# A change to a kernel

A Trainium2 kernel in raw Bass. Each change is traced through the code before it is run; then its result is given, and at the end why.

## The inputs

From the reference program:

~~~python
D_MODEL = 1024
BATCH = 1
SEQ = 512
DEPTH = 1
HEAD_DIM = 64
FOX_HEADS = 8
SWA_Q_HEADS = 8
SWA_KV_HEADS = 2
SWA_GROUP = SWA_Q_HEADS // SWA_KV_HEADS
WINDOW = 128
Q_BLOCK = 128
ROPE_THETA = 10000.0
D_FF = -(-8 * D_MODEL // (3 * 256)) * 256
DEEPNORM_ALPHA = (2 * DEPTH) ** 0.25
DEEPNORM_BETA = (8 * DEPTH) ** -0.25
LN_EPS = 1e-5
FOX_W = FOX_HEADS * HEAD_DIM
SWA_QW = SWA_Q_HEADS * HEAD_DIM
SWA_KVW = SWA_KV_HEADS * HEAD_DIM
IN_COLS = 3 * FOX_W + FOX_HEADS + SWA_QW + 2 * SWA_KVW + 2 * D_MODEL
kernel_name = "fox_swa_sink_gated_hybrid_deepnorm"
_drawn_inputs = setup_inputs
def setup_inputs(seed: int = 0) -> dict:
    key = jax.random.key(seed)
    ks = jax.random.split(key, 16)
    L = DEPTH
    nrm = jax.random.normal
    x = nrm(ks[0], (BATCH, SEQ, D_MODEL), jnp.float32)
    col_scale = jnp.concatenate([
        jnp.ones((2 * FOX_W,), jnp.float32),
        jnp.full((FOX_W,), DEEPNORM_BETA, jnp.float32),
        jnp.ones((FOX_HEADS + SWA_QW + SWA_KVW,), jnp.float32),
        jnp.full((SWA_KVW,), DEEPNORM_BETA, jnp.float32),
        jnp.ones((2 * D_MODEL,), jnp.float32)])
    w_in = nrm(ks[1], (L, D_MODEL, IN_COLS), jnp.float32) * (D_MODEL ** -0.5) * col_scale
    b_forget = 1.0 + 0.1 * nrm(ks[2], (L, FOX_HEADS), jnp.float32)
    attn_sinks = 0.5 * nrm(ks[3], (L, SWA_Q_HEADS), jnp.float32)
    w_o_fox = nrm(ks[4], (L, FOX_W, D_MODEL), jnp.float32) * (FOX_W ** -0.5)
    w_o_swa = nrm(ks[5], (L, SWA_QW, D_MODEL), jnp.float32) * (SWA_QW ** -0.5)
    w_out = nrm(ks[6], (L, D_MODEL, D_MODEL), jnp.float32) * (D_MODEL ** -0.5) * DEEPNORM_BETA
    ln1_g = 1.0 + 0.02 * nrm(ks[7], (L, D_MODEL), jnp.float32)
    ln1_b = 0.02 * nrm(ks[8], (L, D_MODEL), jnp.float32)
    w_gate = nrm(ks[9], (L, D_MODEL, D_FF), jnp.float32) * (D_MODEL ** -0.5)
    w_up = nrm(ks[10], (L, D_MODEL, D_FF), jnp.float32) * (D_MODEL ** -0.5)
    w_down = nrm(ks[11], (L, D_FF, D_MODEL), jnp.float32) * (D_FF ** -0.5) * DEEPNORM_BETA
    ln2_g = 1.0 + 0.02 * nrm(ks[12], (L, D_MODEL), jnp.float32)
    ln2_b = 0.02 * nrm(ks[13], (L, D_MODEL), jnp.float32)
    return {"x": x, "w_in": w_in, "b_forget": b_forget, "attn_sinks": attn_sinks,
            "w_o_fox": w_o_fox, "w_o_swa": w_o_swa, "w_out": w_out,
            "ln1_g": ln1_g, "ln1_b": ln1_b, "w_gate": w_gate, "w_up": w_up,
            "w_down": w_down, "ln2_g": ln2_g, "ln2_b": ln2_b}
def setup_inputs(seed=0):
    import zlib
    import numpy as np
    out = dict(_drawn_inputs(seed))
    spreads = {}
    factors = {'b_forget': 64.0,
     'attn_sinks': 31.676,
     'ln1_g': 2.756,
     'ln1_b': 2.87,
     'ln2_g': 8.362,
     'ln2_b': 7.942}
    for name, (base, spread) in spreads.items():
        noise = np.random.default_rng([zlib.crc32(name.encode()), seed]).standard_normal(out[name].shape)
        drawn = base * np.exp(spread * noise) if base else spread * noise
        out[name] = __import__('jax').numpy.asarray(drawn.astype(out[name].dtype))
    for name, factor in factors.items():
        out[name] = (out[name] * factor).astype(out[name].dtype)
    return out
~~~

## The kernel

This version passes the check below. Parts that the changes do not touch are left out, as marked.

~~~python
from contextlib import ExitStack
import numpy as np
import concourse.bass as bass
from concourse import mybir
ALU = mybir.AluOpType
ACT = mybir.ActivationFunctionType
F32 = mybir.dt.float32
F32R = mybir.dt.float32r
BF16 = mybir.dt.bfloat16
AX_X = mybir.AxisListType.X
P = 128
SEQ = 512
D = 1024
D_FF = 2816
HD = 64
HEADS = 8
FOX_W = HEADS * HD
KV_W = 2 * HD
ALPHA = 2.0 ** 0.25
LN_EPS = 1e-5
SCALE = 1.0 / HD ** 0.5
NEG = -1.0e30
# ... lines 23 to 31 stand in the diff
N_G = 18
N_WO = 34
N_WOUT = 42
# ... lines 35 to 41 stand in the diff
AHEAD = SPL - 1
PART = (slice(0, D // 2), slice(D // 2, D))
LAST_LN = 2 * TB - 1
# ... lines 45 to 52 stand in the diff
WOUT_BANKS = ((6, 7), (0, 1), (2, 3), (4, 5))
DN_BANKS = ((2, 3), (4, 5), (6, 7), (0, 1))
FF_BANKS = ((6, 7), (0, 1))
O_BANK = 1
C_BANK = 0
def unit_step(a):
    return 6 + a if a < 8 else 19 + a - 8
# ... lines 60 to 67 stand in the diff
def score_regions(a):
    if a < 8:
# ... lines 70 to 79 left out
def half(g):
    return slice(g * HD, (g + 1) * HD)
# ... lines 82 to 88 stand in the diff
        def at(name, kb, shape, dt=F32):
            return nc.alloc_sbuf_tensor_at(name, shape, dt, offset=base + int(kb * 1024))
        def sem(name):
            return ctx.enter_context(nc.semaphore(name))
        xh = at("xh", 0, [P, KC, SEQ], F32R)
        xl = at("xl", 16, [P, KC, SEQ], F32R)
        mh = at("mh", 0, [P, KC, SEQ], F32R)
# ... lines 96 to 101 left out
        q_s = at("q_s", 32, [P, HEADS, SEQ], F32R)
        kh_s = at("kh_s", 48, [P, 2, SEQ], F32R)
        kl_s = at("kl_s", 52, [P, SEQ], F32R)
        v_s = at("v_s", 54, [P, TB, 2, 2 * HD], F32R)
        rope1 = [at("rope1_even", 58, [P, SEQ]), at("rope1_odd", 146, [P, SEQ])]
        rope2 = at("rope2", 60, [P, SEQ])
        rope3 = at("rope3", 62, [P, SEQ])
        gates = at("gates", 32, [P, KC, 2, SEQ])
        hTh = at("hTh", 32, [P, KC, SEQ], F32R)
        hTl = at("hTl", 48, [P, KC, SEQ], F32R)
        kh_f = at("kh_f", 64, [P, HEADS, SEQ], F32R)
        kl_f = at("kl_f", 80, [P, 4, SEQ], F32R)
        q_f = at("q_f", 88, [P, HEADS, SEQ], F32R)
        v_f = at("v_f", 104, [P, TB, HEADS, 2 * HD], F32R)
        o_f = at("o_f", 88, [P, 4, 2, SEQ], F32R)
        o_s = at("o_s", 120, [P, 4, 2, SEQ], F32R)
# ... lines 118 to 124 stand in the diff
        mt1 = at("mt1", 136, [P, SEQ])
        mt2 = at("mt2", 138, [P, SEQ])
        mg = at("mg", 140, [P, 2, SEQ])
        raw = at("raw", 151, [P, RAW * D])
        sh = at("sh", 159, [P, SPL * D + 64], F32R)
        sl = at("sl", 175.25, [P, SPL * D + 64], F32R)
        cs = at("cs", 191.5, [P, 2, SEQ])
# ... lines 132 to 135 left out
        stack = at("stack", 196.5, [P, TB, 64])
        bias_l = at("bias_l", 195.5, [32, 2, SEQ], F32R)
        ident = at("ident", 199.5, [P, P])
# ... lines 139 to 143 left out
        bf_sb = at("bf_sb", 204.8125, [P, HEADS])
        sink_sb = at("sink_sb", 204.875, [P, HEADS])
        fg = at("fg", 205, [P, 10, TB * HEADS])
# ... lines 147 to 157 left out
        ps = ctx.enter_context(nc.psum_tensor("ps", [P, 8, 512], F32))
        x_landed = [sem(f"x_landed{c}") for c in range(KC)]
        part_landed = [sem(f"part_landed{k}") for k in range(4)]
        part_hi = sem("part_hi")
        part_lo = sem("part_lo")
# ... lines 163 to 168 stand in the diff
        consts_made = sem("consts_made")
        x_hi = sem("x_hi")
# ... lines 171 to 173 left out
        slab_done = sem("slab_done")
        rope_rot = sem("rope_rot")
        rope_cos = sem("rope_cos")
        rope_sin = sem("rope_sin")
# ... lines 178 to 183 stand in the diff
        v_hi = sem("v_hi")
        v_taken = sem("v_taken")
        gate_taken = sem("gate_taken")
        fg_dve = sem("fg_dve")
# ... lines 188 to 200 left out
        probT_hi = sem("probT_hi")
# ... lines 202 to 228 left out
        ff_done = sem("ff_done")
        a_hi = sem("a_hi")
# ... lines 231 to 238 stand in the diff
            return raw[:, (n % RAW) * D:(n % RAW + 1) * D]
# ... lines 240 to 255 stand in the diff
                if c < 2:
                    sp.dma_start(first_raw[:, 0, PART[c]], slabs[0][:, PART[c]]).then_inc(part_landed[c], 16)
            for q in range(2):
                sp.dma_start(first_raw[:, 1, PART[q]], slabs[1][:, PART[q]]).then_inc(part_landed[2 + q], 16)
# ... lines 260 to 271 stand in the diff
                    sp.wait_ge((ln_left, ln_right)[half], TB + t + 1)
                    cols = slice(512 * half, 512 * half + 512)
                    sp.dma_start(out[t * P:(t + 1) * P, cols], res[:, t, cols]).then_inc(out_landed, 16)
            sp.wait_ge(out_landed, 16 * 2 * TB)
        @block.gpsimd
        def _(pool):
            pool.memset(ident[:, :], 0.0).then_inc(consts_made, 1)
            pool.memset(ones[:, :], 1.0).then_inc(consts_made, 1)
            pool.memset(mask_b[:, :], 0.0).then_inc(consts_made, 1)
            pool.memset(stack[:, :, :], 1.0).then_inc(consts_made, 1)
            pool.wait_ge(consts_made, 4)
            pool.affine_select(out=ident[:, :], in_=ident[:, :], compare_op=ALU.not_equal, fill=1.0,
                               base=0, pattern=[[-1, P]], channel_multiplier=1).then_inc(consts_made, 1)
            pool.affine_select(out=tri[:, :], in_=ones[:, :], compare_op=ALU.is_ge, fill=0.0,
                               base=0, pattern=[[1, P]], channel_multiplier=-1).then_inc(consts_made, 1)
            pool.affine_select(out=mask_b[:, 0:P], in_=mask_b[:, 0:P], compare_op=ALU.is_gt, fill=NEG,
                               base=0, pattern=[[1, P]], channel_multiplier=-1).then_inc(consts_made, 1)
            pool.affine_select(out=mask_b[:, P:2 * P], in_=mask_b[:, P:2 * P], compare_op=ALU.is_ge, fill=NEG,
                               base=0, pattern=[[-1, P]], channel_multiplier=1).then_inc(consts_made, 1)
            pool.wait_ge(consts_made, 8)
            pool.tensor_copy(ident_b[:, :], ident[:, :]).then_inc(consts_made, 1)
            pool.memset(eps_sb[:, :], LN_EPS).then_inc(consts_made, 1)
            pool.wait_ge(x_landed[KC - 1], 16)
# ... lines 295 to 301 stand in the diff
                else:
                    pool.wait_ge(rope_sum, k)
                pool.tensor_tensor(rope3[:, :], rope2[:, :], cs[:, 1, :], ALU.mult).then_inc(rope_sin, 1)
            def slab_lo(n):
                pool.wait_ge(hi_ready, n + 1)
                pool.wait_ge(lo_ready, n)
                pool.tensor_tensor(slot(sl, n), raw_of(n), slot(sh, n).bitcast(F32), ALU.subtract)\
# ... lines 309 to 314 left out
            pool.dma_start(ln1p[:, 0, :], ln1_g.partition_broadcast(P)).then_inc(res_landed, 16)
            pool.dma_start(ln1p[:, 1, :], ln1_b.partition_broadcast(P)).then_inc(res_landed, 16)
            def reciprocal_root(k):
# ... lines 318 to 321 left out
                pool.tensor_scalar(v, mv[:, k % 2, 1:2], LN_EPS, -0.5, ALU.add, ALU.mult).then_inc(ln_newton, 1)
                pool.wait_ge(ln_rec, k + 1)
                pool.wait_ge(ln_newton, 2 * k + 1)
                pool.tensor_scalar(y, r, v, r, ALU.mult, ALU.mult).then_inc(ln_newton, 1)
                pool.wait_ge(ln_newton, 2 * k + 2)
                pool.tensor_scalar(y, y, 1.5, r, ALU.add, ALU.mult).then_inc(ln_rstd, 1)
            def right_half(k):
# ... lines 329 to 331 left out
                pool.tensor_tensor(r, r, b, ALU.add).then_inc(ln_right, 1)
# ... lines 333 to 341 left out
            pool.wait_ge(slab_done, N_FF)
            pool.dma_start(ln2p[:, 0, :], ln2_g.partition_broadcast(P)).then_inc(ln2_landed, 16)
            pool.dma_start(ln2p[:, 1, :], ln2_b.partition_broadcast(P)).then_inc(ln2_landed, 16)
# ... lines 345 to 351 left out
        def _(act):
            def slab_hi(n):
                if n < FIRST:
                    act.wait_ge(first_landed[n], 16)
                else:
                    act.wait_ge(slab_landed[n % RAW], landed_count(n))
                    act.wait_ge(slab_done, n - SPL + 1)
                act.activation(slot(sh, n, width_of(n)), raw_of(n), ACT.Copy).then_inc(hi_ready, 1)
            def rope_rotate(n, k):
                b = proj_bank(n)
                act.wait_ge(slab_done, n + 1)
                act.wait_ge(rope_cos, k + 1)
                if k:
                    act.wait_ge(rope_sin, k)
                else:
# ... lines 367 to 396 stand in the diff
                        last = act.activation(q_f[half(g), 2 * (n - N_QF) + g, :], ps[half(g), b, :], ACT.Copy,
                                              scale=SCALE)
                    last.then_inc(qk_hi, 1)
                elif N_KF <= n < N_V:
                    act.wait_ge(slab_done, n + 1)
                    for g in range(2):
                        for dst in range(2):
                            last = act.activation(kh_f[half(dst), 2 * (n - N_KF) + g, :], ps[half(g), b, :], ACT.Copy)
                    last.then_inc(qk_hi, 1)
                elif n == N_G - 1:
                    act.wait_ge(slab_done, n + 1)
                    for t in range(TB):
                        act.activation(v_f[:, t, :, 0:HD], ps[:, V_BANKS[t], :].rearrange("p (h d) -> p h d", d=HD),
                                       ACT.Copy).then_inc(v_hi, 1)
                elif N_G <= n < N_WO:
                    act.wait_ge(slab_done, n + 1)
                    m, w = (n - N_G) // 2, (n - N_G) % 2
                    act.activation(gates[:, m, w, :], ps[:, b, :], ACT.Copy).then_inc(gate_taken, 1)
# ... lines 415 to 429 left out
            def take_probT(a):
# ... lines 431 to 433 left out
                for k, (bank, w) in enumerate(pt_parts(a)):
                    act.activation(pth[:, 512 * k:512 * k + w], ps[:, bank, 0:w], ACT.Copy).then_inc(probT_hi, 1)
            def take_o_low(a):
# ... lines 437 to 440 left out
                act.activation(o_low[half(g), :], ps[half(1), O_BANK, :], ACT.Copy).then_inc(o_low_done, 1)
# ... lines 442 to 446 left out
            def rstd_root(k):
                act.wait_ge(ln_var, k + 1)
                if k == 0:
                    act.wait_ge(consts_made, 10)
                act.activation(rstd[:, k % 2, 1:2], mv[:, k % 2, 1:2], ACT.Sqrt, bias=eps_sb[:, :]).then_inc(ln_root, 1)
            def scale_right(k):
# ... lines 453 to 455 left out
                act.activation(r, r, ACT.Copy, scale=rstd[:, k % 2, 3:4]).then_inc(ln_scaled, 1)
            def h_hi(t):
                act.wait_ge(hT_done, t + 1)
                for half in range(2):
                    src = ps[:, WOUT_BANKS[t][half], :].rearrange("p (c q) -> p c q", c=4)
# ... lines 461 to 466 left out
            for c in range(KC):
                act.wait_ge(x_landed[c], 16)
                act.activation(xh[:, c, :], x_raw[:, c, :], ACT.Copy).then_inc(x_hi, 1)
# ... lines 470 to 475 left out
            def exp_table():
                act.activation(warm[:, :], eps_sb[:, :], ACT.Exp)
# ... lines 478 to 485 stand in the diff
                for a in units_at(n, 1):
                    take_probT(a)
# ... lines 488 to 494 stand in the diff
                    m = n - N_WO
                    act.wait_ge(gate_taken, 2 * m + 2)
                    act.activation(gates[:, m, :, :], gates[:, m, :, :], ACT.Sigmoid).then_inc(gate_sig, 1)
                slab_hi(n + AHEAD)
                if n == N_V:
                    act.wait_ge(fg_dve, 3)
                    act.activation(fg[:, 2, :], fg[:, 1, :], ACT.Exp, scale=-1.0).then_inc(fg_act, 1)
# ... lines 502 to 509 stand in the diff
                    act.activation(mh[:, m, :], mg[:, m % 2, :], ACT.Copy).then_inc(merge_hi, 1)
            for k in range(2):
# ... lines 512 to 525 left out
            def silu(f):
                act.wait_ge(slab_done, N_FF + 2 * f + 1)
# ... lines 528 to 532 left out
            for k in range(2):
                act.wait_ge(ff_done, k + 1)
                act.activation(ah[:, k, :], ffT[:, k, :], ACT.Copy).then_inc(a_hi, 1)
            with act.Fori(1, FT // 2) as i:
                for r in range(4):
                    m = N_FF + r + AHEAD + 1
                    if r % 2:
                        fi = r // 2
                        act.wait_ge(slab_done, i * 4 + (N_FF + r))
                        act.wait_ge(ff_done, i * 2 + (fi - 1))
                        act.activation(sg[:, fi, :], ps[:, FF_BANKS[fi][0], :], ACT.Silu).then_inc(silu_done, 1)
                    act.wait_ge(slab_landed[m % RAW], i * (16 * 4 // RAW) + landed_count(m))
                    act.wait_ge(slab_done, i * 4 + (m - SPL + 1))
                    act.activation(slot(sh, m), raw_of(m), ACT.Copy).then_inc(hi_ready, 1)
            def down_step(i, r, slab, split):
                m = N_DN + r + AHEAD + 1
                if split:
                    act.wait_ge(slab_done, i * 4 + (N_DN + r - 1))
# ... lines 551 to 554 left out
                if slab:
                    act.wait_ge(slab_landed[m % RAW], i * (16 * 4 // RAW) + landed_count(m))
                    act.wait_ge(slab_done, i * 4 + (m - SPL + 1))
                    act.activation(slot(sh, m), raw_of(m), ACT.Copy).then_inc(hi_ready, 1)
# ... lines 559 to 568 left out
        def _(dve):
            def slab_lo(n):
# ... lines 571 to 574 left out
                dve.tensor_tensor(slot(sl, n, w), raw_of(n), slot(sh, n, w).bitcast(F32),
                                  ALU.subtract).then_inc(lo_ready, 1)
            def low(dst, src, hi):
                return dve.tensor_tensor(dst, src, hi.bitcast(F32), ALU.subtract)
            def rope_cosine(n, k):
                dve.wait_ge(slab_done, n + 1)
                if k == 0:
                    dve.wait_ge(cs_landed, 16)
# ... lines 583 to 589 stand in the diff
                dve.wait_ge(rope_cos, k + 1)
                dve.tensor_tensor(rope1[k % 2][:, :], rope1[k % 2][:, :], rope3[:, :], ALU.add).then_inc(rope_sum, 1)
            def rope_low(n, k):
# ... lines 593 to 614 stand in the diff
                        h = 2 * (n - N_QF) + g
                        last = dve.scalar_tensor_tensor(
                            out=q_f[half(1 - g), h, :], in0=ps[half(g), b, :], scalar=SCALE,
                            in1=q_f[half(g), h, :].bitcast(F32), op0=ALU.mult, op1=ALU.subtract)
                    last.then_inc(qk_taken, 1)
                elif N_KF <= n < N_V:
                    dve.wait_ge(qk_hi, n - N_QF + 1)
                    for g in range(2):
                        last = low(kl_f[half(g), n - N_KF, :], ps[half(g), b, :], kh_f[half(g), 2 * (n - N_KF) + g, :])
# ... lines 624 to 630 stand in the diff
            def fg_step(ins):
                fgn[0] += 1
# ... lines 633 to 643 stand in the diff
                fg_step(dve.tensor_tensor(az, z, az, ALU.max))
                dve.wait_ge(fg_act, 1)
                fg_step(dve.tensor_scalar(u, e, 1.0, None, ALU.add))
                fg_step(dve.tensor_scalar(um, u, -1.0, None, ALU.add))
                fg_step(dve.tensor_tensor(d, e, um, ALU.subtract))
                fg_step(dve.reciprocal(ru, u))
                fg_step(dve.tensor_tensor(d, d, ru, ALU.mult))
# ... lines 651 to 654 left out
            def bias_stacks():
# ... lines 656 to 660 left out
                dve.wait_ge(consts_made, 4)
# ... lines 662 to 694 left out
            def normalise(a):
                b = a % 2
                dve.wait_ge(exp_done, a + 1)
                if a < 8:
                    dve.tensor_tensor(den[:, b, :], den[:, b, :], esink[:, b, :], ALU.add).then_inc(den_part, 1)
# ... lines 700 to 702 left out
                for i, (_, _, w, _, off) in enumerate(score_regions(a)):
                    last = dve.tensor_scalar(prob[:, off:off + w], prob[:, off:off + w],
                                             rden[:, b, i:i + 1], None, ALU.mult)
                last.then_inc(norm_done, 1)
            def take_probT(a):
                for k, (bank, w) in enumerate(pt_parts(a)):
                    dve.wait_ge(probT_hi, probT_parts_before(a) + k + 1)
                    last = low(ptl[:, 512 * k:512 * k + w], ps[:, bank, 0:w], pth[:, 512 * k:512 * k + w])
                last.then_inc(probT_taken, 1)
            def sum_o(a):
# ... lines 713 to 718 left out
            def take_o(a):
                j, g = unit_place(a)
                dst = o_s if a < 8 else o_f
                dve.wait_ge(o_hi, a + 1)
                dve.wait_ge(o_sum_done, a + 1)
                low(dst[half(g), j, 1, :], o_sum[half(g), :], dst[half(g), j, 0, :]).then_inc(o_lo, 1)
            def merge(m):
                b = 2 + 2 * (m % 2)
                dve.wait_ge(slab_done, N_WO + m + 1)
# ... lines 728 to 730 left out
                dve.tensor_tensor(mt1[:, :], gates[:, m, 0, :], ps[:, b, :], ALU.mult).then_inc(merge_part, 1)
                dve.tensor_tensor(mt2[:, :], gates[:, m, 1, :], ps[:, b + 1, :], ALU.mult).then_inc(merge_taken, 1)
# ... lines 733 to 736 left out
                dve.tensor_tensor(mg[:, m % 2, :], mt1[:, :], mt2[:, :], ALU.add).then_inc(merge_sum, 1)
# ... lines 738 to 746 left out
            def layer_norm(k):
# ... lines 748 to 758 left out
                def residual(q):
                    if k == TB - 1:
                        dve.wait_ge(slab_done, N_FF)
# ... lines 762 to 792 left out
                for q in range(2 if k == LAST_LN else 1):
# ... lines 794 to 796 left out
                    dve.scalar_tensor_tensor(out=r, in0=r, scalar=rstd[:, s, 3:4], in1=params[:, 1, cols[q]],
                                             op0=ALU.mult, op1=ALU.add).then_inc(ln_right if q else ln_left, 1)
            def h_lo(t):
                tok = slice(t * P, (t + 1) * P)
                for q in range(2):
                    dve.wait_ge(hT_hi, 2 * t + q + 1)
                    src = ps[:, WOUT_BANKS[t][q], :].rearrange("p (c q) -> p c q", c=4)
# ... lines 804 to 817 left out
            for n in range(2, AHEAD + 1):
                slab_lo(n)
# ... lines 820 to 831 stand in the diff
                for a in units_at(n, 1):
                    take_probT(a)
# ... lines 834 to 841 left out
                    normalise(a)
                for a in units_at(n, 2):
# ... lines 844 to 851 stand in the diff
                    forget_gate()
                if N_WO < n <= N_WOUT:
# ... lines 854 to 861 left out
            def hidden(f):
                dve.wait_ge(silu_done, f + 1)
                dve.wait_ge(slab_done, N_FF + 2 * f + 2)
                dve.tensor_tensor(ffT[:, f, :], sg[:, f, :], ps[:, FF_BANKS[f][1], :], ALU.mult).then_inc(ff_done, 1)
# ... lines 866 to 869 left out
            for k in range(2):
                dve.wait_ge(a_hi, k + 1)
                low(al[:, k, :], ffT[:, k, :], ah[:, k, :]).then_inc(a_lo, 1)
            with dve.Fori(1, FT // 2) as i:
                for r in range(4):
                    m = N_FF + r + AHEAD + 1
                    if r % 2:
                        fi = r // 2
                        dve.wait_ge(silu_done, i * 2 + (fi + 1))
                        dve.wait_ge(slab_done, i * 4 + (N_FF + r + 1))
# ... lines 880 to 883 left out
                    low(slot(sl, m), raw_of(m), slot(sh, m)).then_inc(lo_ready, 1)
            def down_step(i, r, slab, split):
# ... lines 886 to 891 left out
                if slab:
                    dve.wait_ge(hi_ready, i * 4 + (m + 1))
                    low(slot(sl, m), raw_of(m), slot(sh, m)).then_inc(lo_ready, 1)
# ... lines 895 to 902 left out
        def _(pe):
            def mm3(dst, lh, ll, rh, rl, start, stop):
                pe.matmul(dst, lh, rh, start=start, stop=False)
# ... lines 906 to 912 stand in the diff
                j, g = unit_place(a)
                regions = score_regions(a)
                q, kh = (q_s[:, u, :], kh_s[:, g, :]) if a < 8 else (q_f[:, u, :], kh_f[:, u, :])
# ... lines 916 to 921 stand in the diff
                    pe.wait_ge(qk_taken, 8)
# ... lines 923 to 929 stand in the diff
                for i, (bank, col, w, k0, _) in enumerate(regions):
                    pe.matmul(ps[:, bank, col:col + w], q[:, i * P:(i + 1) * P], kh[:, k0 * P:k0 * P + w],
                              start=bank not in seen, stop=False, skip_group_check=True)
                    seen.add(bank)
                for i, (bank, col, w, k0, _) in enumerate(regions):
                    pe.matmul(ps[:, bank, col:col + w], q[half(g), i * P:(i + 1) * P], kl[:, k0 * P:k0 * P + w],
# ... lines 936 to 940 left out
                for i, (bank, col, w, _, _) in enumerate(regions):
                    mw = min(w, 2 * P) if a < 8 else P
# ... lines 943 to 948 stand in the diff
                    pe.wait_ge(rope_rot, 4)
                if a >= 1:
                    pe.wait_ge(probT_taken, a)
                keys = key_regions(a)
                for i, (_, _, w, _, off) in enumerate(score_regions(a)):
                    k0 = i + 1 - w // P
                    for kb in range(k0, i + 1):
                        col = keys[kb][0] + (i - kb) * P
                        last = pe.transpose(ps[:, 5 + col // 512, col % 512:col % 512 + P],
                                            prob[:, off + (kb - k0) * P:off + (kb - k0 + 1) * P], ident[:, :])
                last.then_inc(probT_done, 1)
# ... lines 960 to 967 stand in the diff
                    v = v_s[:, kb, g, :] if a < 8 else v_f[:, kb, a - 8, :]
                    for part in (pth, ptl):
# ... lines 970 to 973 left out
            def cumulative():
                pe.wait_ge(fg_dve, 11)
                pe.wait_ge(qk_taken, 8)
                lf = fg[:, 9, :]
                for t in range(TB):
                    dst = ps[:, C_BANK, t * HEADS:(t + 1) * HEADS]
                    for s in range(t):
                        pe.matmul(dst, ones[:, :], lf[:, s * HEADS:(s + 1) * HEADS], start=(s == 0), stop=False)
                    last = pe.matmul(dst, tri[:, :], lf[:, t * HEADS:(t + 1) * HEADS], start=(t == 0), stop=True)
                last.then_inc(cum_done, 1)
            def stacks():
                pe.wait_ge(fg_dve, 18)
                for t in range(TB):
# ... lines 987 to 994 stand in the diff
                    pe.wait_ge(exp_done, 8)
                    pe.wait_ge(qk_taken, 7)
                elif n == N_G:
                    pe.wait_ge(bias_ready, 2)
                elif N_G < n < 30:
# ... lines 1000 to 1007 left out
                elif N_WO + 2 <= n < N_WOUT:
                    pe.wait_ge(merge_taken, n - N_WO - 1)
            def slab(n, between):
                if n >= 2:
# ... lines 1012 to 1023 stand in the diff
                        if t == 1:
                            between()
                        for i in range(2):
                            c = 2 * (n - N_V) + i
                            tok = slice(t * P, (t + 1) * P)
                            last = mm3(ps[:, V_BANKS[t], :], xh[:, c, tok], xl[:, c, tok],
# ... lines 1030 to 1049 left out
                last.then_inc(slab_done, 1)
# ... lines 1051 to 1057 left out
            for n in range(N_WOUT):
                for a in units_at(n, 0):
# ... lines 1060 to 1065 stand in the diff
                    stacks()
                slab(n, lambda: turn(n))
            def by_blocks(n0, first, count, lhs, banks, slab_wait, hook, signal_slabs):
                end = first + count - 1
                for t in range(TB):
# ... lines 1071 to 1074 left out
                    for c, q in order:
# ... lines 1076 to 1080 left out
                        if signal_slabs and t == TB - 1:
                            if q == 1:
                                last.then_inc(slab_done, 1)
                        elif c == end:
                            last.then_inc(block_done, 1)
            for c in range(KC - WOUT_TAIL):
# ... lines 1087 to 1096 left out
                last.then_inc(slab_done, 1)
# ... lines 1098 to 1112 left out
            by_blocks(N_WOUT, KC - WOUT_TAIL, WOUT_TAIL, merged, WOUT_BANKS, wait_wout, between_wout, True)
            def ff_slab(n, f, w, tokens, signal):
# ... lines 1115 to 1117 left out
                if signal:
                    last.then_inc(slab_done, 1)
# ... lines 1120 to 1139 left out
            def down(i, r, peel):
# ... lines 1141 to 1148 left out
                last.then_inc(slab_done, 1)
# ... lines 1150 to 1160 left out
def rope_table():
    half = HD // 2
    freq = (np.float32(10000.0) ** (-np.arange(half, dtype=np.float32) / np.float32(half))).astype(np.float32)
# ... lines 1164 to 1169 stand in the diff
    cols = np.cumsum([FOX_W, FOX_W, FOX_W, HEADS, FOX_W, KV_W, KV_W, D, D])
    qf, kf, vf, fl, qs, ks, vs, gf, gs = np.split(w_in, cols[:-1], axis=1)
    def by_columns(w):
        n = w.shape[1] // P
# ... lines 1174 to 1199 stand in the diff
        "ln1_g": np.ascontiguousarray(a["ln1_g"][0]),
        "ln1_b": np.ascontiguousarray(a["ln1_b"][0]),
        "ln2_g": np.ascontiguousarray(a["ln2_g"][0]),
        "ln2_b": np.ascontiguousarray(a["ln2_b"][0]),
# ... lines 1204 to 1211 left out
~~~

## The check

Each version is built for the chip and then run in the instruction-level simulator with its race detector on. The run must end, and the outputs must be finite and agree with the reference within bounds. A version can fail by a data race, a semaphore race, a deadlock, NaN or inf, wrong values, a read of memory that it has not written, or a refusal by the build. The simulator fills memory that was never written with NaN and refuses most reads of bytes that still belong to an earlier tile.

## Change 1, to the kernel above

~~~diff
--- before.py
+++ after.py
@@ -23,9 +23,8 @@
 TB = SEQ // P
 KC = D // P
 FT = D_FF // P
-N_KS = 0
-N_QS = (1, 2, 4, 5)
-N_VF = 3
+N_QS = (0, 1, 4, 5)
+N_VK = (2, 3)
 N_QF = 6
 N_KF = 10
 N_V = 14
@@ -35,7 +34,7 @@
 N_FF = 50
 N_DN = N_FF + 2 * FT
 SLABS = N_DN + FT
-VF_W = KV_W + HEADS
+VK_W = 2 * KV_W + HEADS
 FIRST = 4
 RAW = 2
 SPL = 4
@@ -45,8 +44,9 @@
 N_CUM = 16
 WOUT_TAIL = 4
 DN_TAIL = 4
-ROPE_SLABS = (N_KS, *N_QS)
-ROPE_BANKS = (7, 0, 6, 5, 1)
+ROPE_BANKS = (7, 0, 6, 5)
+VK_BANKS = slice(1, 5)
+K_BANK = 7
 POOL_LO = (*range(10, 17), *range(N_FF, N_FF + 3))
 UNITS = 16
 V_BANKS = (2, 3, 4, 7)
@@ -60,8 +60,8 @@
 def units_at(n, stage):
     return [a for a in range(UNITS) if unit_step(a) + stage == n]
 def proj_bank(n):
-    if n in ROPE_SLABS:
-        return ROPE_BANKS[ROPE_SLABS.index(n)]
+    if n in N_QS:
+        return ROPE_BANKS[N_QS.index(n)]
     if n < N_V:
         return 0 if n % 2 else 7
     return 1 if n >= 30 and n % 2 == 0 else 0
@@ -82,7 +82,7 @@
 def unit_place(a):
     u = a % 8
     return u // 2, u % 2
-def program(nc, xT, x, slabs, vf_slab, rope, sel, b_forget, sinks, ln1_g, ln1_b, ln2_g, ln2_b, out):
+def program(nc, xT, x, slabs, vk_slabs, rope, rope_tok, sel, b_forget, sinks, ln1_g, ln1_b, ln2_g, ln2_b, out):
     ctx = ExitStack()
     with ctx:
         base = -(-nc.sbuf_base // 64) * 64
@@ -118,7 +118,10 @@
         res = at("res", 64, [P, TB, D])
         ln1p = at("ln1p", 80, [P, 2, D])
         ffT = at("ffT", 88, [P, FT, SEQ])
-        first_raw = at("first_raw", 104, [P, FIRST, KC * VF_W])
+        first_raw = at("first_raw", 104, [P, FIRST, KC // 2 * VK_W])
+        k_rot = at("k_rot", 136, [P, TB, 2, 2, HD // 2])
+        k_sin = at("k_sin", 138, [P, TB, 2, 2, HD // 2])
+        cs_tok = at("cs_tok", 140, [P, TB, 2, HD // 2])
         prob = at("prob", 136, [P, 1280])
         pth = at("pth", 141, [P, 1280], F32R)
         ptl = at("ptl", 146, [P, 1280], F32R)
@@ -163,6 +166,7 @@
         first_landed = {n: sem(f"first_landed{n}") for n in range(2, FIRST)}
         slab_landed = [sem(f"slab_landed{r}") for r in range(RAW)]
         cs_landed = sem("cs_landed")
+        cs_tok_landed = sem("cs_tok_landed")
         small_landed = sem("small_landed")
         res_landed = sem("res_landed")
         ln2_landed = sem("ln2_landed")
@@ -178,6 +182,12 @@
         rope_sum = sem("rope_sum")
         rope_hi = sem("rope_hi")
         rope_done = sem("rope_done")
+        k_part = sem("k_part")
+        k_rotated = sem("k_rotated")
+        kT_done = sem("kT_done")
+        kT_hi = sem("kT_hi")
+        ks_taken = sem("ks_taken")
+        vs_hi = sem("vs_hi")
         vs_taken = sem("vs_taken")
         qk_hi = sem("qk_hi")
         qk_taken = sem("qk_taken")
@@ -231,8 +241,10 @@
         a_lo = sem("a_lo")
         out_landed = sem("out_landed")
         def slot(ring, n, width=D):
-            s = n % SPL
-            return ring[:, s * D:s * D + width]
+            start = slot_start(n)
+            return ring[:, start:start + width]
+        def slot_start(n):
+            return 2 * D + KC // 2 * VK_W if n == N_VK[1] else n % SPL * D
         def raw_of(n):
             if n < FIRST:
                 return first_raw[:, n, 0:width_of(n)]
@@ -240,16 +252,16 @@
         def landed_count(n):
             return 16 * ((n - FIRST) // RAW + 1)
         def width_of(n):
-            return KC * VF_W if n == N_VF else D
+            return KC // 2 * VK_W if n in N_VK else D
         block = ctx.enter_context(nc.Block())
         @block.sync
         def _(sp):
             def load(n):
                 if n < FIRST:
-                    src = vf_slab if n == N_VF else slabs[n]
+                    src = vk_slabs[n - N_VK[0]]
                     sp.dma_start(first_raw[:, n, 0:width_of(n)], src).then_inc(first_landed[n], 16)
                 else:
-                    sp.dma_start(raw[:, (n % RAW) * D:(n % RAW + 1) * D], slabs[n - 1])\
+                    sp.dma_start(raw[:, (n % RAW) * D:(n % RAW + 1) * D], slabs[n - 2])\
                         .then_inc(slab_landed[n % RAW], 16)
             for c in range(KC):
                 sp.dma_start(x_raw[:, c, :], xT[c]).then_inc(x_landed[c], 16)
@@ -260,12 +272,14 @@
             sp.dma_start(cs[:, :, :], rope).then_inc(cs_landed, 16)
             for n in range(2, FIRST + RAW):
                 load(n)
+                if n == 2:
+                    sp.dma_start(cs_tok[:, :, :, :], rope_tok).then_inc(cs_tok_landed, 16)
             with sp.Fori(0, (SLABS - FIRST - RAW) // RAW) as i:
                 for r in range(RAW):
                     n = FIRST + RAW + r
                     sp.wait_ge(lo_ready, i * RAW + (n - RAW + 1))
                     sp.dma_start(raw[:, (n % RAW) * D:(n % RAW + 1) * D],
-                                 slabs[bass.ds(i * RAW + (n - 1), 1)].rearrange("a p n -> (a p) n"))\
+                                 slabs[bass.ds(i * RAW + (n - 2), 1)].rearrange("a p n -> (a p) n"))\
                         .then_inc(slab_landed[n % RAW], 16)
             for t in range(TB):
                 for half in range(2):
@@ -295,7 +309,7 @@
             pool.dma_start(sel_sb[:, :], sel).then_inc(small_landed, 16)
             pool.dma_start(bf_sb[:, :], b_forget.partition_broadcast(P)).then_inc(small_landed, 16)
             pool.dma_start(sink_sb[:, :], sinks.partition_broadcast(P)).then_inc(small_landed, 16)
-            for k in range(len(ROPE_SLABS)):
+            for k in range(len(N_QS)):
                 pool.wait_ge(rope_rot, k + 1)
                 if k == 0:
                     pool.wait_ge(cs_landed, 16)
@@ -367,30 +381,27 @@
                     act.wait_ge(x_lo, KC)
                 for q in range(4):
                     last = act.activation(rope2[32 * (q ^ 1):32 * (q ^ 1) + 32, :], ps[32 * q:32 * q + 32, b, :],
-                                          ACT.Copy, scale=1.0 if n == N_KS else SCALE)
+                                          ACT.Copy, scale=SCALE)
                 last.then_inc(rope_rot, 1)
             def rope_split(n, k):
                 act.wait_ge(rope_sum, k + 1)
-                if n == N_KS:
-                    for g in range(2):
-                        for dst in range(2):
-                            last = act.activation(kh_s[half(dst), g, :], rope1[k % 2][half(g), :], ACT.Copy)
-                else:
-                    j = N_QS.index(n)
-                    for g in range(2):
-                        last = act.activation(q_s[half(g), 2 * j + g, :], rope1[k % 2][half(g), :], ACT.Copy)
+                for g in range(2):
+                    last = act.activation(q_s[half(g), 2 * k + g, :], rope1[k % 2][half(g), :], ACT.Copy)
                 last.then_inc(rope_hi, 1)
+            def keys_hi():
+                act.wait_ge(kT_done, 1)
+                for g in range(2):
+                    for dst in range(2):
+                        last = act.activation(kh_s[half(dst), g, :], ps[half(g), K_BANK, :], ACT.Copy)
+                last.then_inc(kT_hi, 1)
             def take(n):
                 b = proj_bank(n)
-                if n == N_VF:
+                if n == N_VK[1]:
                     act.wait_ge(slab_done, n + 1)
-                    act.wait_ge(fg_dve, 1)
-                    for a in range(2):
-                        last = act.activation(
-                            v_s[:, 2 * a:2 * a + 2, :, 0:HD],
-                            ps[:, 2 + a, 0:2 * VF_W].rearrange("p (b c) -> p b c", b=2)[:, :, 0:KV_W]
-                            .rearrange("p b (g d) -> p b g d", g=2), ACT.Copy)
-                    last.then_inc(v_hi, 1)
+                    act.wait_ge(k_part, 2)
+                    act.activation(v_s[:, :, :, 0:HD],
+                                   ps[:, VK_BANKS, 0:KV_W].rearrange("p t (g d) -> p t g d", g=2),
+                                   ACT.Copy).then_inc(vs_hi, 1)
                 elif N_QF <= n < N_KF:
                     act.wait_ge(slab_done, n + 1)
                     for g in range(2):
@@ -478,8 +489,10 @@
             act.wait_ge(consts_made, 10)
             exp_table()
             for n in range(1, N_WOUT + KC - WOUT_TAIL + 1):
-                if n - 1 in ROPE_SLABS and n < N_QF:
-                    rope_rotate(n - 1, ROPE_SLABS.index(n - 1))
+                if n == N_QS[-2] + 1:
+                    keys_hi()
+                if n - 1 in N_QS and n < N_QF:
+                    rope_rotate(n - 1, N_QS.index(n - 1))
                 take(n - 1)
                 for a in units_at(n, 2):
                     take_o_low(a)
@@ -488,7 +501,7 @@
                 for a in units_at(n, 0):
                     exps(a)
                 if n == N_QF:
-                    rope_rotate(n - 1, len(ROPE_SLABS) - 1)
+                    rope_rotate(n - 1, len(N_QS) - 1)
                 for a in units_at(n, 2):
                     take_o(a)
                 if N_WO <= n < N_WOUT:
@@ -502,8 +515,8 @@
                     act.wait_ge(fg_dve, 4)
                     act.activation(fg[:, 4, :], fg[:, 3, :], ACT.Ln).then_inc(fg_act, 1)
                     exp_table()
-                if n - 1 in ROPE_SLABS:
-                    rope_split(n - 1, ROPE_SLABS.index(n - 1))
+                if n - 1 in N_QS:
+                    rope_split(n - 1, N_QS.index(n - 1))
                 if N_WO < n <= N_WOUT:
                     m = n - 1 - N_WO
                     act.wait_ge(merge_sum, m + 1)
@@ -583,7 +596,7 @@
                 if k >= 2:
                     dve.wait_ge(rope_done, k - 1)
                 dve.scalar_tensor_tensor(out=rope1[k % 2][:, :], in0=ps[:, proj_bank(n), :],
-                                         scalar=1.0 if n == N_KS else SCALE, in1=cs[:, 0, :],
+                                         scalar=SCALE, in1=cs[:, 0, :],
                                          op0=ALU.mult, op1=ALU.mult).then_inc(rope_cos, 1)
             def rope_add(k):
                 dve.wait_ge(rope_sin, k + 1)
@@ -593,22 +606,32 @@
                 dve.wait_ge(rope_sum, k + 1)
                 dve.wait_ge(rope_hi, k + 1)
                 for g in range(2):
-                    if n == N_KS:
-                        last = low(kl_s[half(g), :], rope1[k % 2][half(g), :], kh_s[half(g), g, :])
-                    else:
-                        h = 2 * N_QS.index(n) + g
-                        last = low(q_s[half(1 - g), h, :], rope1[k % 2][half(g), :], q_s[half(g), h, :])
+                    h = 2 * k + g
+                    last = low(q_s[half(1 - g), h, :], rope1[k % 2][half(g), :], q_s[half(g), h, :])
                 last.then_inc(rope_done, 1)
+            def rotate_keys():
+                dve.wait_ge(cs_tok_landed, 16)
+                k = ps[:, VK_BANKS, KV_W:2 * KV_W].rearrange("p t (g h d) -> p t g h d", g=2, h=2)
+                cos, sin = (cs_tok[:, :, w, :].unsqueeze(2).broadcast_to([P, TB, 2, HD // 2]) for w in range(2))
+                for h in range(2):
+                    dve.tensor_tensor(k_rot[:, :, :, h, :], k[:, :, :, h, :], cos, ALU.mult)
+                for h in range(2):
+                    dve.tensor_tensor(k_sin[:, :, :, h, :], k[:, :, :, 1 - h, :], sin, ALU.mult).then_inc(k_part, 1)
+                dve.wait_ge(k_part, 2)
+                for h in range(2):
+                    dve.tensor_tensor(k_rot[:, :, :, h, :], k_rot[:, :, :, h, :], k_sin[:, :, :, h, :],
+                                      ALU.add if h else ALU.subtract).then_inc(k_rotated, 1)
+            def keys_low():
+                dve.wait_ge(kT_hi, 1)
+                for g in range(2):
+                    last = low(kl_s[half(g), :], ps[half(g), K_BANK, :], kh_s[half(g), g, :])
+                last.then_inc(ks_taken, 1)
             def take(n):
                 b = proj_bank(n)
-                if n == N_VF:
-                    dve.wait_ge(v_hi, 1)
-                    for a in range(2):
-                        last = low(v_s[:, 2 * a:2 * a + 2, :, HD:2 * HD],
-                                   ps[:, 2 + a, 0:2 * VF_W].rearrange("p (b c) -> p b c", b=2)[:, :, 0:KV_W]
-                                   .rearrange("p b (g d) -> p b g d", g=2),
-                                   v_s[:, 2 * a:2 * a + 2, :, 0:HD])
-                    last.then_inc(vs_taken, 1)
+                if n == N_VK[1]:
+                    dve.wait_ge(vs_hi, 1)
+                    low(v_s[:, :, :, HD:2 * HD], ps[:, VK_BANKS, 0:KV_W].rearrange("p t (g d) -> p t g d", g=2),
+                        v_s[:, :, :, 0:HD]).then_inc(vs_taken, 1)
                 elif N_QF <= n < N_KF:
                     dve.wait_ge(qk_hi, n - N_QF + 1)
                     for g in range(2):
@@ -624,7 +647,7 @@
                     last.then_inc(qk_taken, 1)
                 elif n == N_G - 1:
                     for t in range(TB):
-                        dve.wait_ge(v_hi, t + 2)
+                        dve.wait_ge(v_hi, t + 1)
                         low(v_f[:, t, :, HD:2 * HD], ps[:, V_BANKS[t], :].rearrange("p (h d) -> p h d", d=HD),
                             v_f[:, t, :, 0:HD]).then_inc(v_taken, 1)
             fgn = [0]
@@ -633,11 +656,11 @@
                 ins.then_inc(fg_dve, 1)
                 dve.wait_ge(fg_dve, fgn[0])
             def forget_logits():
-                dve.wait_ge(slab_done, N_VF + 1)
+                dve.wait_ge(slab_done, N_VK[1] + 1)
                 dve.wait_ge(small_landed, 48)
-                logit = ps[:, 2:4, 0:2 * VF_W].rearrange("p a (b c) -> p a b c", b=2)[:, :, :, KV_W:VF_W]
-                bf = bf_sb[:, :].unsqueeze(1).unsqueeze(1).broadcast_to([P, 2, 2, HEADS])
-                fg_step(dve.tensor_tensor(fg[:, 0, :].rearrange("p (a b h) -> p a b h", a=2, b=2), logit, bf, ALU.add))
+                logit = ps[:, VK_BANKS, 2 * KV_W:VK_W]
+                bf = bf_sb[:, :].unsqueeze(1).broadcast_to([P, TB, HEADS])
+                fg_step(dve.tensor_tensor(fg[:, 0, :].rearrange("p (t h) -> p t h", t=TB), logit, bf, ALU.add))
             def forget_gate():
                 z, az, e, u, lnu, um, d, ru, mn, lf = (fg[:, k, :] for k in range(10))
                 fg_step(dve.tensor_scalar(az, z, -1.0, None, ALU.mult))
@@ -820,12 +843,15 @@
             for n in range(1, N_WOUT + KC - WOUT_TAIL + 1):
                 for a in units_at(n, 0):
                     maxima(a)
-                if n - 1 in ROPE_SLABS:
-                    rope_cosine(n - 1, ROPE_SLABS.index(n - 1))
-                if n - 2 in ROPE_SLABS:
-                    rope_low(n - 2, ROPE_SLABS.index(n - 2))
-                if n == N_VF + 1:
+                if n - 1 in N_QS:
+                    rope_cosine(n - 1, N_QS.index(n - 1))
+                if n == N_QS[-2] + 1:
+                    keys_low()
+                if n - 2 in N_QS:
+                    rope_low(n - 2, N_QS.index(n - 2))
+                if n == N_VK[1] + 1:
                     forget_logits()
+                    rotate_keys()
                 take(n - 1)
                 for a in units_at(n, 2):
                     sum_o(a)
@@ -844,8 +870,8 @@
                     take_o(a)
                 if N_WO < n <= N_WOUT:
                     merge(n - 1 - N_WO)
-                if n - 1 in ROPE_SLABS:
-                    rope_add(ROPE_SLABS.index(n - 1))
+                if n - 1 in N_QS:
+                    rope_add(N_QS.index(n - 1))
                 if n + AHEAD not in POOL_LO:
                     slab_lo(n + AHEAD)
                 if n == N_V:
@@ -906,7 +932,7 @@
                 pe.matmul(dst, ll, rh, start=False, stop=False)
                 return pe.matmul(dst, lh, rl, start=False, stop=stop)
             def cut(n, a, b):
-                s = (n % SPL) * D
+                s = slot_start(n)
                 return sh[:, s + a:s + b], sl[:, s + a:s + b]
             def scores(a):
                 u = a % 8
@@ -916,6 +942,7 @@
                 kl = kl_s[half(g), :] if a < 8 else kl_f[half(g), j, :]
                 if a == 0:
                     pe.wait_ge(vs_taken, 1)
+                    pe.wait_ge(ks_taken, 1)
                     pe.wait_ge(consts_made, 9)
                 elif a == 8:
                     pe.wait_ge(v_taken, TB)
@@ -923,7 +950,7 @@
                 else:
                     pe.wait_ge(exp_done, a)
                 if a < 8:
-                    pe.wait_ge(rope_done, 2 + j)
+                    pe.wait_ge(rope_done, 1 + j)
                 else:
                     pe.wait_ge(bias_l_ready, u + 1)
                 seen = set()
@@ -943,6 +970,14 @@
                     last = pe.matmul(ps[:, bank, col + w - mw:col + w], ident_b[:, :], mask_b[:, 2 * P - mw:2 * P],
                                      start=False, stop=True, skip_group_check=True)
                 last.then_inc(scores_done, 1)
+            def turn_keys():
+                pe.wait_ge(k_rotated, 2)
+                pe.wait_ge(rope_rot, 1)
+                pe.wait_ge(consts_made, 9)
+                for t in range(TB):
+                    last = pe.transpose(ps[:, K_BANK, t * P:(t + 1) * P],
+                                        k_rot[:, t, :, :, :].rearrange("p g h d -> p (g h d)"), ident[:, :])
+                last.then_inc(kT_done, 1)
             def transposes(a):
                 pe.wait_ge(norm_done, a + 1)
                 if a == 0:
@@ -960,8 +995,6 @@
             def values(a):
                 _, g = unit_place(a)
                 pe.wait_ge(probT_taken, a + 1)
-                if a == 0:
-                    pe.wait_ge(rope_rot, 5)
                 if a >= 1:
                     pe.wait_ge(o_sum_done, a)
                 for kb, (col, w) in enumerate(key_regions(a)):
@@ -987,8 +1020,10 @@
                     last = pe.transpose(ps[0:64, C_BANK, t * P:(t + 1) * P], stack[:, t, :], ident[:, :])
                 last.then_inc(stackT_done, 1)
             def bank_free(n):
-                if n in (6, 7):
-                    pe.wait_ge(rope_rot, n - 5)
+                if n == 6:
+                    pe.wait_ge(ks_taken, 1)
+                elif n == 7:
+                    pe.wait_ge(rope_rot, 2)
                 elif 8 <= n < N_V:
                     pe.wait_ge(qk_taken, n - 7)
                 elif n == N_V:
@@ -1012,12 +1047,13 @@
                     pe.wait_ge(lo_ready, n + 1)
                 bank_free(n)
                 b = proj_bank(n)
-                if n == N_VF:
+                if n in N_VK:
                     for t in range(TB):
-                        dst = ps[:, 2 + t // 2, (t % 2) * VF_W:(t % 2 + 1) * VF_W]
-                        for c in range(KC):
+                        dst = ps[:, VK_BANKS.start + t, 0:VK_W]
+                        for i in range(KC // 2):
+                            c = KC // 2 * (n - N_VK[0]) + i
                             tok = slice(t * P, (t + 1) * P)
-                            last = mm3(dst, xh[:, c, tok], xl[:, c, tok], *cut(n, c * VF_W, (c + 1) * VF_W),
+                            last = mm3(dst, xh[:, c, tok], xl[:, c, tok], *cut(n, i * VK_W, (i + 1) * VK_W),
                                        start=(c == 0), stop=(c == KC - 1))
                 elif N_V <= n < N_G:
                     for t in range(TB):
@@ -1060,6 +1096,8 @@
                     scores(a)
                 for a in units_at(n, 2):
                     values(a)
+                if n == N_QS[-1]:
+                    turn_keys()
                 if n == N_CUM:
                     cumulative()
                 if n == N_CUM + 1:
@@ -1164,6 +1202,12 @@
     ang = (np.arange(SEQ, dtype=np.float32)[None, :] * freq[:, None]).astype(np.float32)
     cos, sin = np.cos(ang).astype(np.float32), np.sin(ang).astype(np.float32)
     return np.ascontiguousarray(np.stack([np.concatenate([cos] * 4), np.concatenate([-sin, sin] * 2)], axis=1))
+def rope_table_by_token():
+    half = HD // 2
+    freq = (np.float32(10000.0) ** (-np.arange(half, dtype=np.float32) / np.float32(half))).astype(np.float32)
+    ang = (np.arange(SEQ, dtype=np.float32)[:, None] * freq[None, :]).astype(np.float32)
+    table = np.stack([np.cos(ang), np.sin(ang)], axis=1).astype(np.float32)
+    return np.ascontiguousarray(table.reshape(TB, P, 2, half).transpose(1, 0, 2, 3))
 def head_selector():
     return (np.arange(32)[:, None] % HEADS == np.arange(HEADS)[None, :]).astype(np.float32)
 def lay_out_slabs(w_in, w_o_fox, w_o_swa, w_out, w_gate, w_up, w_down):
@@ -1174,26 +1218,28 @@
         return w.reshape(KC, P, n, P).transpose(2, 1, 0, 3).reshape(n, P, D)
     qs = qs.reshape(D, 2, 4, HD).transpose(0, 2, 1, 3).reshape(D, FOX_W)
     os_ = w_o_swa.reshape(2, 4, HD, D).transpose(1, 0, 2, 3).reshape(FOX_W, D)
-    qs, ks = by_columns(qs), by_columns(ks)
+    qs = by_columns(qs)
     v = vf.reshape(4, 2, P, FOX_W).transpose(0, 2, 1, 3).reshape(4, P, D)
     gates = np.stack([by_columns(gf), by_columns(gs)], axis=1).reshape(16, P, D)
     wo = by_columns(np.concatenate([w_o_fox, os_]))
     ff = np.stack([by_columns(w_gate), by_columns(w_up)], axis=1).reshape(2 * FT, P, D)
-    slabs = np.concatenate([ks, qs[:2], qs[2:], by_columns(qf), by_columns(kf), v, gates, wo,
+    slabs = np.concatenate([qs, by_columns(qf), by_columns(kf), v, gates, wo,
                             w_out.reshape(KC, P, D), ff, w_down.reshape(FT, P, D)])
-    vs_f = np.concatenate([vs, fl], axis=1).reshape(KC, P, VF_W).transpose(1, 0, 2).reshape(P, KC * VF_W)
-    return np.ascontiguousarray(slabs), np.ascontiguousarray(vs_f)
+    vk = np.concatenate([vs, ks, fl], axis=1).reshape(2, KC // 2, P, VK_W).transpose(0, 2, 1, 3)
+    vk = vk.reshape(2, P, KC // 2 * VK_W)
+    return np.ascontiguousarray(slabs), np.ascontiguousarray(vk)
 def kernel(**inputs):
     import concourse.bacc as bacc
     from concourse.bass_utils import run_bass_kernel_spmd
     a = {k: np.asarray(v) for k, v in inputs.items()}
-    slabs, vf = lay_out_slabs(*(a[k][0] for k in ("w_in", "w_o_fox", "w_o_swa", "w_out", "w_gate", "w_up", "w_down")))
+    slabs, vk = lay_out_slabs(*(a[k][0] for k in ("w_in", "w_o_fox", "w_o_swa", "w_out", "w_gate", "w_up", "w_down")))
     arrays = {
         "xT": np.ascontiguousarray(a["x"][0].T.reshape(KC, P, SEQ)),
         "x": np.ascontiguousarray(a["x"][0]),
         "slabs": slabs,
-        "vf_slab": vf,
+        "vk_slabs": vk,
         "rope": rope_table(),
+        "rope_tok": rope_table_by_token(),
         "sel": head_selector(),
         "b_forget": np.ascontiguousarray(a["b_forget"][0]),
         "sinks": np.ascontiguousarray(a["attn_sinks"][0]),
~~~

### Trace

1. Hunks in order.
- Constants: `N_QS = (0, 1, 4, 5)`, `N_VK = (2, 3)`, `VK_W` = 264, rope banks 7, 0, 6, 5, `VK_BANKS` 1..4, `K_BANK` 7.
- `proj_bank` and the signature follow these.
- `first_raw` rows shrink from 1088 to 1056 floats. New `k_rot` at 136, `k_sin` at 138, `cs_tok` at 140 KiB.
- Seven new semaphores.
- `slot_start(3)` = 3104.
- SP: slab index `n - 2`; `cs_tok` load.
- Pool: rope loop has 4 trips.
- ACT: `keys_hi` reads bank 7; `take(3)` reads banks 1..4 and raises `vs_hi`.
- DVE: `rotate_keys`, `keys_low`, `take(3)`, the `v_hi` wait drops to `t + 1`, and `forget_logits` is reshaped.
- PE: `cut`; `scores` waits; `turn_keys`; the `rope_rot, 5` wait is removed; `bank_free(6, 7)`; slabs 2 and 3 write banks 1..4.
- Host layout.

2. Split ring. `sh` holds `SPL * D + 64` = 4160 floats. Slot 2 covers 2048..3104 and slot 3 covers 3104..4160, which fits exactly. Slab 6 writes 2048..3072 after `slab_done >= n - SPL + 1` = 3. Slab 7 writes 3072..4096, which overlaps slab 2's tail and slab 3, after `slab_done >= 4`; both readers have finished by then. `slab_lo` waits on `hi_ready` in the Pool form; the DVE form's waits are left out.

3. Slab indices. `slabs` now starts with four `qs` slabs. n = 0, 1 read `slabs[0]`, `slabs[1]`; n = 4 reads `slabs[2]`, n = 5 `slabs[3]`, n = 6 `slabs[4]`, the first `qf`. The loop at i = 0, r = 0 has n = 6 and index 4. The indices agree.

4. SBUF placement. `first_raw`: 4 × 1056 × 4 = 16896 B, 104..120.5 KiB. `k_rot` and `k_sin` hold 4·2·2·32·4 = 2048 B each and `cs_tok` 1024 B, so together 136..141 KiB. Does `prob` (136..141) get written while these are live? Its first write is `exps(0)` at ACT step 6, after `scores(0)`, which waits `ks_taken`, hence `kT_hi`, `kT_done`, `k_rotated`. All uses of the three tensors precede it. Where `x_raw` sits is left out, so an overlap with the early `cs_tok` DMA cannot be checked.

5. Accumulation in banks 1..4. Each token block has its own bank and 264 columns, under 512. c runs 0..3 in slab 2 and 4..7 in slab 3, with `start` at c = 0 and `stop` at c = 7. Nothing else writes those banks between the two slabs: slabs 0, 1, 4, 5 use banks 7, 0, 6, 5. The host columns `[vs, ks, fl]` match 0:128, 128:256 and 256:264.

6. PSUM readers of banks 1..4. The Trainium skill, "PSUM — Partial Sum Buffer", states that two engines on one bank × quadrant collide, read against read included. At DVE step 4, `forget_logits` waits `slab_done >= 4` and then for its own completion through `fg_step`. `rotate_keys` then issues two cosine products with no increment and two sine products with `k_part`. ACT waits `k_part, 2` in place of `fg_dve, 1`, and DVE's `take(3)` waits `vs_hi`. `scores(0)` waits `vs_taken` before banks are reused. The cosine reads carry no semaphore of their own; step 7 treats that. Each product has one PSUM input and a 4-D operand, as the former `logit` did.

7. Same-engine dependency in `rotate_keys`. The cosine products write `k_rot`; after `dve.wait_ge(k_part, 2)` the add and subtract read it. Is the write ordered before the read? The Trainium skill, "VectorE: DVE Perf Modes", warns that a same-engine read-after-write without a semaphore can be stale, and that a semaphore or one intervening DVE op removes it. Here two sine ops intervene, and the semaphore sits on them, behind the cosine ops in a strict FIFO queue. The wait therefore follows the later instructions, and ACT's wait on `k_part` rests on the same chain. The two final ops touch disjoint h halves. The rotation is k1·cos − k2·sin for h = 0 and k2·cos + k1·sin for h = 1, matching the `[-sin, sin]` table. `cs_tok[p, t]` is token t·128 + p, as in bank 1 + t.

8. Bank 7. Slab 0 writes it. `rope_cosine(0)` reads it, then `rope_rotate(0)` after `rope_cos >= 1`. `turn_keys` waits `rope_rot, 1`, so both reads are done. The transposes give partitions (g, d) and columns of tokens. `keys_hi` waits `kT_done`, `keys_low` waits `kT_hi`, and slab 6 (bank 7) waits `ks_taken`. Slab 7 (bank 0) waits `rope_rot, 2`, the rotate of slab 1. The chain is complete. `kh_s` and `kl_s` are written here before `scores(0)` reads them.

9. Deadlock walk.
- PE step 5 runs `turn_keys` before slab 5 and needs `k_rotated` = 2 from DVE step 4, which needs `slab_done >= 4` and `small_landed`.
- ACT step 4: `take(3)` needs `k_part`. DVE step 4 needs earlier `rope_low(1)` at step 3, fed by `rope_split(1)` at ACT step 2.
- DVE step 4 then does `take(3)` on `vs_hi` and `slab_lo(7)` on `slab_hi(7)`, both ACT step 4.
- ACT step 5: `keys_hi` needs `kT_done`; PE has run slab 4, whose `lo_ready >= 5` came at step 1.
- DVE step 5: `rope_cosine(4, 2)` waits `rope_done >= 1`, met at step 2; then `keys_low`. ACT `rope_rotate(4, 2)` waits `rope_cos >= 3` and `rope_sin >= 2`. `rope_add(2)` and `rope_split(4, 2)` follow.
- PE step 6: `scores(0)` needs `rope_done >= 1`.
- DVE step 6: `maxima(0)`, `rope_cosine(5, 3)`, `rope_low(4, 2)`; ACT rotates k = 3 after `exps(0)`.
No cycle appears.

10. Counts. `rope_done` ends at 4, and unit j waits `1 + j`: j = 0 gives 1, j = 3 gives 4, produced by `rope_low(k = j)`, which writes heads 2j and 2j + 1. `v_hi` now counts only the four `v_f` copies, so `t + 1` runs 1..4. `rope_rot` ends at 4. The `rope1` parity reuse is guarded by `rope_done, k - 1`.

11. Unchanged `pe.wait_ge(rope_rot, 4)` in `transposes(0)`. It writes banks 5, 6 and possibly 7. Formerly the fourth rotate read bank 5; now the third reads bank 6 and the fourth reads bank 5, so 4 covers both. That fourth rotate comes at ACT step 6 and needs only `slab_done >= 6` and DVE step 6's cosine, which precedes `normalise(0)`. The position of `turn(n)` is left out.

12. Removed wait `rope_rot, 5` in `values(0)`. It guarded `O_BANK` 1, the old fifth rope bank. Bank 1 now holds block 0 of the VK projection; its last reader raises `vs_taken`, which PE waits on in `scores(0)` at step 6, before `values(0)` at step 8. The removal is needed, as the count never reaches 5.

13. Operands. The transposes read fp32 `k_rot` with fp32 `ident`, made before `consts_made` reaches 9, and write PSUM. Pool touches no PSUM. `low` into `kl_s` has one PSUM input and one SBUF input. ACT's `v_s` copy reads four banks in one instruction with 3 free dims, all on matching shapes (t, g, d).

14. Weighing. No printed line shows a certain fault. The riskiest new accesses are the cosine writes to `k_rot`, closed by `dve.wait_ge(k_part, 2)`, and the reuse of bank 7, closed by `rope_rot, 1` and `ks_taken`. The residual risk is a race at the unseen `x_raw` placement against 136..141 KiB. The version is expected to pass.

Verdict before the run: it passes the check (chance of passing: 77 in 100).

### Result

The version failed with a data race.

~~~text
RaceCondition: Single-core race (core 0)
WRITE(ptl_84) without proper synchronization with prior op READ(rope1_odd_63) which is DVE instruction #61, but this WRITE is only synchronized with DVE instructions through #59.
Prior Instruction I-1274 : DVE TensorTensor wait:S[rope_hi]>=4 out=[dt.float32r@q_s_58_set+265216:[[4096, 64], [1, 512]]] in=[dt.float32@rope1_odd_63_set:[[512, 64], [1, 512]], dt.float32@q_s_58_set+3072:[[4096, 64], [1, 512]]] op=AluOpType.subtract 
Current Instruction I-1280 : DVE TensorTensor wait:S[probT_hi]>=1 out=[dt.float32r@ptl_84_set:[[1280, 128], [1, 512]]] in=[dt.float32@ps_set+2560:[[4096, 128], [1, 512]], dt.float32@pth_83_set:[[1280, 128], [1, 512]]] op=AluOpType.subtract 
~~~

## Trying a fix

The message pairs two DVE instructions: #61 reads `rope1_odd` under `rope_hi` >= 4, and a later write of `ptl` knows DVE only through #59. `rope1_odd` occupies 146..148 KiB, `ptl` 146..151. With `N_QS` ending at 5, k = 3, which uses the odd buffer, runs `rope_low(5, 3)` at step 7; formerly k = 3 was slab 4, at step 6, before `normalise(0)`, and k = 4 was even. `take_probT(0)` also runs at step 7, and its `probT_hi` chain reaches back only to `norm_done` of step 6. Program order alone does not order the write. A repair must make the first `ptl` write wait for `rope_done` = 4, raised by `rope_low`'s last subtraction. `take_probT` is where the bytes change owner. Of the other reused buffers, `k_rot`, `k_sin` and `cs_tok` are covered through `kT_done`.

~~~diff
--- before.py
+++ after.py
@@ -729,4 +729,6 @@
                 last.then_inc(norm_done, 1)
             def take_probT(a):
+                if a == 0:
+                    dve.wait_ge(rope_done, len(N_QS))
                 for k, (bank, w) in enumerate(pt_parts(a)):
                     dve.wait_ge(probT_hi, probT_parts_before(a) + k + 1)
~~~

`rope_done` reaches 4 with the last `rope_low` subtraction, queued earlier in the same DVE step, so the wait orders both odd-buffer reads before `ptl` and cannot form a cycle. Later units follow DVE's passed wait. No count or address changes. The remaining risk is a second fault after step 7 that this race hid, such as one resting on left-out bank or buffer lines; the printed waits make that unlikely. Chance of passing: 86 in 100.

The patched version passed the check.

The run confirms that the added wait removes the reported race and that no further fault shows in the check; the patched version was not run on a chip. The patch cures the fault and keeps the change. "reaches back only to `norm_done`" is false: ACT's `rope_split(5, 3)` waits `rope_sum` 4 first, which DVE raises after `normalise(0)` but still before `rope_low(5, 3)`. "A repair must" is too strong as well: `qk_taken` 1, raised by `take(6)` behind both subtractions, could carry the same order, though that was not run. The wait could also end `rope_low` for k = 3; here, DVE work in between need not wait.

## Why change 1 failed

The rule comes from the message: a DVE write needs proper synchronization with the earlier DVE read, a wait or an explicit drain, even on the same engine. Before the change, `norm_done` gave that chain, leading through `transposes(0)` to `probT_hi`, and the last rope used `rope1_even`. The first lines of ACT's `take_probT` (431 to 433) are left out, so the link from `transposes(0)` to `probT_hi` is read from the order of the calls and not from a printed wait.

The Trainium skill, "VectorE: DVE Perf Modes", measures same-engine read-after-write; for this write-after-read, harm on a chip is unsettled and not run.

The trace in hindsight. Step 10 closed too early: "The `rope1` parity reuse is guarded by `rope_done, k - 1`." That holds between rope trips only. It took no account of other tensors on those bytes, nor of the parity that each query slab changes when `N_KS` is dropped.

The printed `at("rope1_odd", 146, ...)` and `at("ptl", 146, ...)` show the alias, but step 4 checked placement only for `first_raw` and the new tensors at 136..141 KiB.

Step 9 ended its walk at step 6. One more step would have put `rope_low(5, 3)` and `take_probT(0)` side by side.

Step 11's "needs only" is false, though harmless: the fourth rotate also waits `rope_sin` 3, by `act.wait_ge(rope_sin, k)`.

Step 14's "No printed line shows a certain fault" is false: the two offsets, the `k % 2` index and the order of the two calls in the DVE loop are all printed. It named the right class of risk at the wrong place; the message does not mention `x_raw` or `cs_tok`. The orderings of steps 7 and 8 hold, and the patched version keeps the `k_rot` and bank 7 lines unchanged.

To carry over. When a change renumbers trips that pick a buffer by parity in a kernel with hand-placed SBUF offsets, recompute the step of each buffer's last read and write, and list every tensor whose bytes overlap it. To pass this check, the first write by a compute engine under the other name needs a semaphore chain from those accesses, also on the same engine, where an explicit drain serves too.
